# A change to a kernel

A Trainium2 kernel in raw Bass. Each change is traced through the code before it is run; then its result is given, and at the end why.

## The inputs

From the reference program:

~~~python
D_MODEL = 1024
BATCH = 1
SEQ = 512
DEPTH = 2
GRID_W = 64
CTX_LEN = 256
HEAD_DIM = 64
N_MIXERS = 4
GROUP_HEADS = D_MODEL // (N_MIXERS * HEAD_DIM)
GROUP_WIDTH = GROUP_HEADS * HEAD_DIM
KV_HEADS = GROUP_HEADS // 2
KV_WIDTH = KV_HEADS * HEAD_DIM
Q_BLOCK = 128
WINDOW = 128
ROPE_THETA = 10000.0
GLA_DK = HEAD_DIM // 2
GLA_KW = GROUP_HEADS * GLA_DK
GLA_GATE_RANK = 16
GLA_GATE_TAU = 16.0
GLA_CHUNK = 64
MLSTM_CHUNK = 64
D_FF = 4 * D_MODEL
N_MOD = 6
EPS = 1e-6
NEG = -1e30
IN_SPLITS = (GROUP_WIDTH, KV_WIDTH, KV_WIDTH,
             GROUP_WIDTH, KV_WIDTH, KV_WIDTH,
             GLA_KW, GLA_KW, GROUP_WIDTH, GROUP_WIDTH, 2 * GLA_GATE_RANK,
             GROUP_WIDTH, GROUP_WIDTH, GROUP_WIDTH, GROUP_WIDTH,
             2 * GROUP_HEADS, 2 * GROUP_HEADS)
IN_WIDTH = sum(IN_SPLITS)
kernel_name = 'hybrid_parallel_heads_dit_block'
_drawn_inputs = setup_inputs
def setup_inputs(seed: int = 0) -> dict:
    key = jax.random.key(seed)
    ks = jax.random.split(key, 24)
    f32 = jnp.float32
    nrm = lambda k, shape, s: jax.random.normal(k, shape, f32) * s
    D = D_MODEL
    return {
        'x': nrm(ks[0], (BATCH, SEQ, D), 1.0),
        'c': nrm(ks[1], (BATCH, D), 1.0),
        'ctx': nrm(ks[2], (BATCH, CTX_LEN, D), 1.0),
        'c_ctx': nrm(ks[3], (D,), 1.0),
        'w_mod': nrm(ks[4], (DEPTH, D, N_MOD * D), 0.5 * D ** -0.5),
        'b_mod': nrm(ks[5], (DEPTH, N_MOD * D), 0.02),
        'g_norm1': 1.0 + nrm(ks[6], (DEPTH, D), 0.02),
        'g_norm2': 1.0 + nrm(ks[7], (DEPTH, D), 0.02),
        'w_in': nrm(ks[8], (DEPTH, D, IN_WIDTH), D ** -0.5),
        'g_q_a': 1.0 + nrm(ks[9], (DEPTH, HEAD_DIM), 0.02),
        'g_k_a': 1.0 + nrm(ks[10], (DEPTH, HEAD_DIM), 0.02),
        'g_q_b': 1.0 + nrm(ks[11], (DEPTH, HEAD_DIM), 0.02),
        'g_k_b': 1.0 + nrm(ks[12], (DEPTH, HEAD_DIM), 0.02),
        'sink_b': nrm(ks[13], (DEPTH, GROUP_HEADS), 0.5),
        'w_gla_gate': nrm(ks[14], (DEPTH, 2, GLA_GATE_RANK, GLA_KW), GLA_GATE_RANK ** -0.5),
        'b_gla_gate': nrm(ks[15], (DEPTH, 2, GLA_KW), 0.1),
        'g_gla_out': 1.0 + nrm(ks[16], (DEPTH, HEAD_DIM), 0.02),
        'b_mlstm_i': nrm(ks[17], (DEPTH, 2, GROUP_HEADS), 0.1),
        'b_mlstm_f': 3.0 + nrm(ks[18], (DEPTH, 2, GROUP_HEADS), 0.5),
        'g_mlstm_out': 1.0 + nrm(ks[19], (DEPTH, HEAD_DIM), 0.02),
        'w_out': nrm(ks[20], (DEPTH, D, D), D ** -0.5),
        'w_mlp1': nrm(ks[21], (DEPTH, D, D_FF), D ** -0.5),
        'w_mlp2': nrm(ks[22], (DEPTH, D_FF, D), D_FF ** -0.5),
    }
def setup_inputs(seed=0):
    import zlib
    import numpy as np
    out = dict(_drawn_inputs(seed))
    spreads = {}
    factors = {'g_norm1': 6.718,
     'g_norm2': 4.381,
     'g_q_a': 8.0,
     'g_k_a': 8.0,
     'g_q_b': 8.0,
     'g_k_b': 8.0,
     'sink_b': 8.0,
     'b_gla_gate': 8.0,
     'g_gla_out': 8.0,
     'b_mlstm_i': 64.0,
     'g_mlstm_out': 64.0}
    for name, (base, spread) in spreads.items():
        noise = np.random.default_rng([zlib.crc32(name.encode()), seed]).standard_normal(out[name].shape)
        drawn = base * np.exp(spread * noise) if base else spread * noise
        out[name] = __import__('jax').numpy.asarray(drawn.astype(out[name].dtype))
    for name, factor in factors.items():
        out[name] = (out[name] * factor).astype(out[name].dtype)
    return out
~~~

## The kernel

This version passes the check below. Parts that the changes do not touch are left out, as marked.

~~~python
import numpy as np
import concourse.bass as bass
from concourse import mybir
F32 = mybir.dt.float32
F32R = mybir.dt.float32r
BF16 = mybir.dt.bfloat16
U8 = mybir.dt.uint8
ALU = mybir.AluOpType
ACT = mybir.ActivationFunctionType
AX_X = mybir.AxisListType.X
P = 128
D_MODEL = 1024
SEQ = 512
CTX = 256
T = SEQ + CTX
DEPTH = 2
GRID_W = 64
HD = 64
KD = D_MODEL // P
TILES = T // P
LAT_TILES = SEQ // P
GLA_DK = 32
GATE_RANK = 16
GLA_TAU = 16.0
# ... lines 25 to 30 left out
IN_SLOTS = 12
# ... lines 32 to 37 left out
FEATS = 13
ONE_RAW = LAYER_SLOTS + 2
G_OF = (0, 0, 1, 2, 2, 3)
GATE_SLOT = 7
Q_FEATS = (0, 1, 3, 4, 6, 8, 9)
ORDER = ((4, 5, 0, 1, 2, 3), (5, 4, 3, 2, 1, 0))
# ... lines 44 to 47 left out
C_SEL = C_SIN + SEQ
# ... lines 49 to 66 left out
    def add(self, k=1):
        self.n += k
        return self.at(0)
# ... lines 70 to 80 left out
def build(nc, x_in, ctx_in, w_big, w_mod, vecs, consts, gla_gate, rows, out):
    def place(name, off, shape, dt=F32):
        return nc.alloc_sbuf_tensor_at(name, [P] + list(shape), dt, offset=off)
    base = (nc.sbuf_base + 63) // 64 * 64
    cur = [base]
    def keep(name, shape, dt=F32):
        size = int(np.prod(shape)) * {F32: 4, F32R: 4, BF16: 2, U8: 1}[dt]
        off = cur[0]
        cur[0] += (size + 31) // 32 * 32
        return place(name, off, shape, dt)
    xT = keep("xT", [KD, T])
    raw = [keep(f"raw{r}", [KD, WC]) for r in range(2)]
# ... lines 93 to 99 stand in the diff
    m_right = keep("m_right", [P], BF16)
    p_after = keep("p_after", [P], BF16)
    p_before = keep("p_before", [P], BF16)
    vcol = [keep("vcol0", [V_ALL]), keep("vcol1", [LV])]
    cs = keep("cs", [KD, 2])
    modt = [keep(f"modt{l}", [2 * 48]) for l in range(DEPTH)]
    gs = keep("gs", [KD, 2])
    mod_acc_at = cur[0]
# ... lines 108 to 115 left out
    es = keep("es", [2, 4])
    psum_e = keep("psum_e", [2, 4])
    rs = keep("rs", [2, 4])
    dex = keep("dex", [2, TILES])
    mp = keep("mp", [TILES])
# ... lines 121 to 127 stand in the diff
    cos = cst[:, C_COS:C_COS + SEQ]
    sin = cst[:, C_SIN:C_SIN + SEQ]
    sel = cst[:, C_SEL:C_SEL + 8]
    hm8 = cst[:, C_HM:C_HM + 8]
    TB = T * 4
    RH = cur[0]
    RS = RH + KD * TB
    RU = RS + KD * TB
    RV = RU + 16 * TB
# ... lines 137 to 150 left out
    tmp = [place(f"tmp{i}", RV + i * TB, [T]) for i in range(8)]
    ft = [None] * FEATS
    v_ab = place("v_ab", RU + 6 * TB, [TILES, 256])
    for i in range(6):
        ft[i] = place(f"ft{i}", RU + i * TB, [T])
    for i in range(6, FEATS):
        ft[i] = place(f"ft{i}", RU + (i + 2) * TB, [T])
    SPARE = RU + 15 * TB
    vd1 = place("vd1", RV, [TILES, 4, 65])
    sig_r = place("sig_r", RV + 6 * 260 * 4, [TILES, 256])
    vc = place("vc", RV + 6 * 260 * 4, [TILES, 256])
    ro = place("ro", RV + 6 * 516 * 4, [TILES, 512])
    yT_hi = place("yT_hi", RU, [KD, T], F32R)
    yT_lo = place("yT_lo", RU + KD * TB, [KD, T], F32R)
# ... lines 165 to 170 stand in the diff
    prob = [place(f"prob{i}", RS + i * TB, [T]) for i in range(2)]
    probT = [place(f"probT{i}", RS + (2 + i) * TB, [T]) for i in range(2)]
# ... lines 173 to 179 stand in the diff
    ktc = [place(f"ktc{d}", RU + (2 + d) * TB, [T]) for d in range(2)]
    umask = place("umask", RU + 7 * TB, [2, 256])
    HT = 3 * P
    sacc = place("sacc", RU, [3, 4, P])
    eqk = [place(f"eqk{b}", RU + (2 + b) * TB, [2, HT]) for b in range(2)]
    qbd = [place(f"qbd{b}", RU + (4 + 2 * b) * TB, [3, 4, P]) for b in range(2)]
# ... lines 186 to 197 stand in the diff
    o += 2080
    t1 = place("t1", o, [2, 4, 65])
# ... lines 200 to 209 stand in the diff
        return ps[:, b * 512 + a:b * 512 + a + n]
    def pair(g, a=0, n=1024):
        return bank(2 * (g % 2), a, n)
    S = {}
    def sem(name):
        if name not in S:
            S[name] = nc.alloc_semaphore(name)
        return S[name]
    def cols(j, n=1):
        return slice(j * P, (j + n) * P)
    def bc(ap, n):
        return ap.unsqueeze(2).to_broadcast([ap.shape[0], ap.shape[1], n])
# ... lines 222 to 254 left out
    def n_q(l):
        return T if l < DEPTH - 1 else SEQ
# ... lines 257 to 265 left out
    with blk:
# ... lines 267 to 341 left out
            def T_(name):
                return c.setdefault(name, Tally())
# ... lines 344 to 389 left out
        def _(act):
# ... lines 391 to 393 left out
            def T_(name):
                return c.setdefault(name, Tally())
# ... lines 396 to 417 left out
            def step(ins):
                ins.then_inc(sem("act_step"), 1)
                act.wait_ge(sem("act_step"), own.add())
# ... lines 421 to 428 left out
            def norm(l, which, n_t, x_total):
# ... lines 430 to 449 left out
                for k in range(KD):
# ... lines 451 to 458 left out
                    nc.scalar.activation(h_hi[:, k, 0:n_t], tmp[4 + k % 2][:, 0:n_t],
                                         ACT.Copy).then_inc(sem("h_hi_ready"), 1)
# ... lines 461 to 463 left out
            def in_proj(l):
                scale = {6: GLA_DK ** -0.5, 10: HD ** -0.5, 11: HD ** -0.5}
                for s in range(IN_SLOTS):
                    w = l * LAYER_SLOTS + s
                    for m in range(2):
                        g = 2 * s + m
                        if g < FEATS:
                            n = n_q(l) if g in Q_FEATS else T
                            act.wait_ge(sem("big_done"), big.add())
                            if g == 12:
                                ins = nc.scalar.activation(ft[g][:], pair(g, 0, T), ACT.Identity,
                                                           bias=lvec(l, LV_GB), scale=1.0)
                            else:
                                ins = nc.scalar.activation(ft[g][:, 0:n], pair(g, 0, n), ACT.Copy,
                                                           scale=scale.get(g, 1.0))
# ... lines 479 to 490 stand in the diff
                for i, n in enumerate(n_i):
                    nc.scalar.activation(rab[:, i, 0:n], ft[i][:, 0:n], ACT.Square).then_inc(sem("sqab_ready"), 1)
                for i, n in enumerate(n_i):
                    act.wait_ge(sem("msab_ready"), T_("msab").add())
                    nc.scalar.activation(rab[:, i, 0:n], pair(i, 0, n), ACT.Ln, bias=eps[:, 0:1],
                                         scale=1.0 / HD).then_inc(sem("lnab_done"), 1)
                for i, n in enumerate(n_i):
                    act.wait_ge(sem("lnab_done"), T_("lnab").add())
                    nc.scalar.activation(rab[:, i, 0:n], rab[:, i, 0:n], ACT.Exp,
                                         scale=-0.5).then_inc(sem("rab_ready"), 1)
            def attention(l):
# ... lines 502 to 504 left out
                def evac(u):
# ... lines 506 to 511 left out
                    nc.scalar.activation(probT[u % 2][:, 0:len(keys) * P], bank(4, 0, len(keys) * P),
                                         ACT.Copy).then_inc(sem("pt_ready"), 1)
                for u, (m, j, h) in enumerate(units):
# ... lines 515 to 519 left out
                    nc.scalar.activation(prob[u % 2][:, 0:T - lo], pair(u, lo, T - lo), ACT.Exp,
                                         bias=nb[:, jj % 2, h:h + 1], scale=HD ** -0.5,
                                         accum_out=psum_e[:, jj % 2, h:h + 1]).then_inc(sem("exp_done"), 1)
                    if m == 1 and h == 3:
                        nc.scalar.activation(es[:, jj % 2, :], se[:, jj % 2, :],
                                             ACT.Exp).then_inc(sem("es_ready"), 1)
                    if u >= 1:
                        evac(u - 1)
                evac(n - 1)
                T_("nb").add(n), T_("tr").add(n), T_("pv").add(n)
            def gla(l):
                for d in range(2):
# ... lines 532 to 538 stand in the diff
                nc.scalar.activation(ex[:], ex[:], ACT.Exp, scale=1.0 / GLA_TAU).then_inc(sem("ex_ready"), 1)
                nc.scalar.activation(dex[:], dex[:], ACT.Exp, scale=1.0 / GLA_TAU).then_inc(sem("ex_ready"), 1)
                for d in range(2):
                    act.wait_ge(sem("kt_done"), T_("kt").add())
                    nc.scalar.activation(ktc[d][:], pair(d, 0, T), ACT.Copy).then_inc(sem("ktc_ready"), 1)
                act.wait_ge(sem("kdec_ready"), T_("kdec").add(2))
                for d in range(2):
                    nc.scalar.activation(ex[:, d, :], bb[d][:], ACT.Exp,
                                         scale=1.0 / GLA_TAU).then_inc(sem("ex_ready"), 1)
                n_lev = [nt for _, nt in halves(l) for _ in range(8)]
                def level_exp(it, nt):
                    b = it % 2
                    act.wait_ge(sem("e_raw"), T_("er").add())
                    nc.scalar.activation(eqk[b][:, :, 0:nt * P], eqk[b][:, :, 0:nt * P], ACT.Exp,
                                         scale=1.0 / GLA_TAU).then_inc(sem("e_ready"), 1)
                def level_blocks(it, j0, nt):
# ... lines 555 to 559 left out
                    src = eqk[b][:, 0, 0:nt * P] if li > 0 else ft[6][:, j0 * P:(j0 + nt) * P]
# ... lines 561 to 565 left out
                for hf, (j0, nt) in enumerate(halves(l)):
# ... lines 567 to 572 left out
                        level_blocks(it, j0, nt)
                    for t in range(nt):
                        act.wait_ge(sem("oc_done"), T_("oc").add())
                        nc.scalar.activation(y[:, j0 + t, 512:768], bank(4 + (j0 + t) % 2, 0, 256),
# ... lines 577 to 597 stand in the diff
                        j = ORDER[d][s]
                        if l == DEPTH - 1 and j >= LAT_TILES:
                            continue
                        act.wait_ge(sem("mb_done"), T_("mb").add())
                        if k >= 4:
                            act.wait_ge(sem("num_done"), T_("num").n + k - 3)
                        for h in range(4):
                            ins = nc.scalar.activation(wb[s % 2][:, d, h, :], bank(d, h * P, P), ACT.Exp,
                                                       bias=col[:, j, 0, d, h:h + 1], scale=-1.0)
# ... lines 607 to 609 left out
            def finish(l):
                nj = TILES if l == 0 else LAT_TILES
                for j in range(nj):
                    nc.scalar.activation(sqy[:, j, :], y[:, j, 512:1024], ACT.Square).then_inc(sem("sqy_ready"), 1)
                act.wait_ge(sem("ms8_ready"), T_("ms8").add())
                step(nc.scalar.activation(ms8[:, 0:nj * 8], ms8[:, 0:nj * 8], ACT.Ln, bias=eps[:, 0:1],
                                          scale=1.0 / HD))
                nc.scalar.activation(ms8[:, 0:nj * 8], ms8[:, 0:nj * 8], ACT.Exp,
                                     scale=-0.5).then_inc(sem("rstd8_ready"), 1)
                for j in range(nj):
                    act.wait_ge(sem("yt_done"), T_("yt").add())
                    nc.scalar.activation(yT_hi[:, :, cols(j)], pair(j).rearrange("p (k t) -> p k t", k=KD),
                                         ACT.Copy).then_inc(sem("yt_hi"), 1)
            def mlp_quarter(l, n_t, w0, i, last):
                def hid_high(m):
                    act.wait_ge(sem("sq2_ready"), T_("sq2").add())
                    nc.scalar.activation(hid_hi[:, m, 0:n_t], tmp[2 + m % 2][:, 0:n_t],
                                         ACT.Copy).then_inc(sem("hid_hi_ready"), 1)
# ... lines 628 to 675 left out
        def _(dve):
            c = {}
            def T_(name):
                return c.setdefault(name, Tally())
            big = Tally()
            own = Tally()
            def step(ins):
                ins.then_inc(sem("dve_step"), 1)
                dve.wait_ge(sem("dve_step"), own.add())
# ... lines 685 to 743 left out
            def norm(l, which, n_t):
# ... lines 745 to 755 left out
                if l == 0 and which == 1:
                    for r in range(2):
                        dve.wait_ge(sem("mod_used"), FIRST_MODS // 2 * (r + 1))
                        v.tensor_copy(mod_rows[0:2, r * 1024:(r + 1) * 1024],
                                      ps[0:2, r * 1024:(r + 1) * 1024]).then_inc(sem("mod_rows_ready"), 1)
                    dve.wait_ge(sem("mod_cols"), 1)
                    v.tensor_tensor(modt[0][:, 0:4 * FIRST_MODS].rearrange("p (m c) -> p m c", c=2),
                                    bank(6, 0, 4 * FIRST_MODS).rearrange("p (m c) -> p m c", c=2),
                                    bc(lvec(0, LV_BMOD, 2 * FIRST_MODS), 2), ALU.add).then_inc(sem("mod_out"), 1)
# ... lines 765 to 768 left out
                def low(k):
                    dve.wait_ge(sem("h_hi_ready"), T_("hhi").add())
                    v.tensor_tensor(h_lo[:, k, 0:n_t], tmp[4 + k % 2][:, 0:n_t], h_hi[:, k, 0:n_t].bitcast(F32),
                                    ALU.subtract).then_inc(sem("h_ready"), 1)
                for k in range(KD):
                    if k >= 2:
                        dve.wait_ge(sem("h_full"), T_("hf").n + k - 1)
# ... lines 776 to 782 left out
                T_("hf").add(KD)
            def in_proj(l):
                for s in range(IN_SLOTS):
                    has_mod = mod_after(l, s) is not None
                    for m in range(2):
# ... lines 788 to 793 stand in the diff
                            gate(l, 1)
                        if g == FEATS:
                            continue
                        big.add()
                        if g < FEATS:
# ... lines 799 to 801 left out
                        src = pair(g, 0, n * 256).rearrange("p (j c) -> p j c", j=n)
# ... lines 803 to 806 left out
                        elif s == GATE_SLOT + 4:
                            dst = vd1[:, j0:j0 + n, :, 0:64]
                            src = pair(g, 0, n * 256).rearrange("p (j h c) -> p j h c", j=n, h=4)
                        else:
                            dst = ro[:, j0:j0 + n, (s - GATE_SLOT) * 256:(s - GATE_SLOT + 1) * 256]
                        v.tensor_copy(dst, src).then_inc(sem("vt_ready"), 1)
# ... lines 813 to 827 stand in the diff
            def prep_ab(l):
                v.tensor_scalar(nsink[:], rowc[:, 0:4], -1.0, None, ALU.mult)
                for m in range(2):
# ... lines 831 to 867 left out
            def attention(l):
# ... lines 869 to 871 left out
                def tile_out(jj):
# ... lines 873 to 880 left out
                    v.tensor_tensor(y[:, j, m * 256:m * 256 + 256].rearrange("p (h c) -> p h c", h=4),
                                    bank(6 + jp, 0, 256).rearrange("p (h c) -> p h c", h=4),
                                    bc(rs[:, jp, :], 64), ALU.mult).then_inc(sem("yab_ready"), 1)
# ... lines 884 to 897 left out
                        normed(l, 3 + u // 2)
                    if h == 2 and u >= 4:
                        tile_out(u // 4 - 1)
# ... lines 901 to 920 stand in the diff
                    last = v.tensor_tensor_scan(bb[1][:, cols(j)][:, ::-1], one, pre[1][:, cols(j)][:, ::-1], 0.0,
                                                ALU.mult, ALU.add)
                step(last)
                ends = [bb[0][:].rearrange("p (j t) -> p j t", t=P)[:, :, P - 1],
                        bb[1][:].rearrange("p (j t) -> p j t", t=P)[:, :, 0]]
                for d in range(2):
                    v.tensor_copy(dex[:, d, :], ends[d])
                    last = v.tensor_tensor(ex[:, d, :].rearrange("p (j t) -> p j t", t=P), bc(ends[d], P),
                                           bb[d][:].rearrange("p (j t) -> p j t", t=P), ALU.subtract)
                last.then_inc(sem("ex_raw"), 1)
                dve.wait_ge(sem("ex_ready"), T_("ex").add(2))
                for d in range(2):
                    v.tensor_tensor(kdec[d][:], kc[:], ex[:, d, :], ALU.mult).then_inc(sem("kdec_ready"), 1)
                for s in range(TILES - 1):
# ... lines 935 to 937 left out
                    for d in range(2):
                        a, b = ORDER[d][s], ORDER[d][s + 1]
                        last = v.scalar_tensor_tensor(snap[:, d, b, :], snap[:, d, a, :], dex[:, d, a:a + 1],
                                                      umask[:, d, :], ALU.mult, ALU.add)
                    last.then_inc(sem("snap_ready"), 1)
                    dve.wait_ge(sem("snap_ready"), T_("snap").add())
                dve.wait_ge(sem("ex_ready"), T_("ex").add(2))
                for d in range(2):
                    v.tensor_tensor(qe[d][:, 0:n_q(l)], qc[:, 0:n_q(l)], ex[:, d, 0:n_q(l)], ALU.mult).then_inc(sem("qe_ready"), 1)
# ... lines 947 to 952 left out
                def decayed_q(it):
                    hf, li, j0, nt = seq[it]
                    if li > 0:
                        e = eqk[it % 2][:, 0, 0:nt * P]
                        dve.wait_ge(sem("e_ready"), T_("er").add())
                        v.tensor_tensor(e, qc[:, j0 * P:(j0 + nt) * P], e, ALU.mult).then_inc(sem("lev_q"), 1)
                def merge(it):
                    hf, li, j0, nt = seq[it]
                    if li == 0 and hf == 1:
                        dve.wait_ge(sem("oc_done"), T_("oc").n + 3)
                    if it >= 1:
                        dve.wait_ge(sem("lev_merged"), T_("mm").n)
                    for t in range(nt):
                        k = T_("mm").n
                        dve.wait_ge(sem("lev_done"), T_("lev").n + T_("mm").add() - T_("mm0").n)
                        v.copy_predicated(sacc[:, t], lmask[:, li, :].unsqueeze(1).to_broadcast([P, 4, P]),
                                          bank(k % 4).rearrange("p (h t) -> p h t", h=4)).then_inc(sem("lev_merged"), 1)
# ... lines 970 to 973 left out
                        merge(it - 1)
                merge(len(seq) - 1)
                n_mm = sum(q[3] for q in seq)
# ... lines 977 to 1036 stand in the diff
                    for d in range(2):
                        j = ORDER[d][s]
                        if s < TILES - 1:
                            if s >= 1:
# ... lines 1041 to 1052 left out
                    for d in range(2):
                        j = ORDER[d][s]
                        if s < TILES - 1:
                            dve.wait_ge(sem("ud_done"), T_("ud").add())
                            for p_ in range(2):
                                last = v.scalar_tensor_tensor(
                                    cst_d[:, d, nxt, p_, :], cst_d[:, d, cur_, p_, :], dcb[:, 2 * d + p_, j:j + 1],
                                    bank(d, p_ * 65, 65), ALU.mult, ALU.add)
                            last.then_inc(sem("state_ready"), 1)
# ... lines 1062 to 1183 left out
        def _(pe):
            c = {}
            def T_(name):
                return c.setdefault(name, Tally())
# ... lines 1188 to 1238 left out
            def feature_group(g, r, m, mov, n_t, ready=None):
                spans = [(0, SEQ)] + ([(SEQ, T)] if n_t == T else [])
                for k in range(KD):
                    if ready is not None:
                        pe.wait_ge(ready[0], ready[1] + k + 1)
                    for q, (w, hl) in enumerate(passes(r)):
                        for a, b in spans:
                            ins = mm(pair(g, a, b - a), w[:, k, m * P:(m + 1) * P], mov[hl][:, k, a:b],
                                     start=(k == 0 and q == 0), stop=(k == KD - 1 and q == 2))
# ... lines 1248 to 1257 stand in the diff
                    r = wts.n % 2
                    pe.wait_ge(sem("lo_ready"), wts.add())
                    for m in range(2):
                        g = 2 * s + m
                        if g == FEATS:
                            continue
                        if 2 <= g <= FEATS + 1:
                            pe.wait_ge(sem("ft_ready"), ft0 + min(g - 1, FEATS))
# ... lines 1266 to 1269 left out
                        if g == 0:
                            feature_pair(0, r, (h_hi, h_lo), n_q(l), (sem("h_ready"), h0))
                        elif g == 1:
                            continue
# ... lines 1274 to 1279 stand in the diff
                                    for q, (w, hl) in enumerate(passes(r)):
                                        ins = mm(pair(g, (j - j0) * 256, 256), (h_hi, h_lo)[hl][:, k, cols(j)],
                                                 w[:, k, :], start=(k == 0 and q == 0),
# ... lines 1283 to 1287 left out
            def prep_ab(l):
# ... lines 1289 to 1296 left out
                def turn(i):
                    pe.wait_ge(sem("gswap_ready"), T_("gsw").add())
                    mm(bank(4 + i % 4), gswap[:], ft[i][:, 0:SEQ], start=True, stop=True).then_inc(sem("rot_done"), 1)
# ... lines 1300 to 1355 left out
            def gla(l):
# ... lines 1357 to 1376 left out
                for hf, (j0, nt) in enumerate(halves(l)):
                    for li in range(8):
# ... lines 1379 to 1382 left out
                        for t in range(nt):
# ... lines 1384 to 1387 left out
                            mm(bank(k % 4), kk, qbd[b][:, t], start=True, stop=True).then_inc(sem("lev_done"), 1)
                            T_("mm").add()
                    pe.wait_ge(sem("lev_merged"), T_("mg").n + T_("mm").n - T_("mm0").n)
# ... lines 1391 to 1408 left out
            def mlstm(l):
                for a, n in ((0, 4), (4, 2)):
                    for j in range(a, a + n):
                        for p_ in range(2):
                            ins = nc.tensor.transpose(pair(a // 4, (j - a) * 256 + p_ * P, P),
# ... lines 1414 to 1435 stand in the diff
                    outs = [d for d in range(2) if not (l == DEPTH - 1 and ORDER[d][s] >= LAT_TILES)]
                    if s >= 1:
                        pe.wait_ge(sem("state_ready"), st0 + 2 * s)
                    for d in outs:
                        j = ORDER[d][s]
                        mk = (p_after, p_before)[d]
# ... lines 1442 to 1448 stand in the diff
                        for p_ in range(2):
                            ins = mm(bank(2 + d, p_ * 256, 256), ft[10 + p_][:, cols(j)],
                                     qdb[:, 2 * p_:2 * p_ + 2, cols(j)], start=True, stop=True)
                        ins.then_inc(sem("qk_done"), 1)
                    if s < TILES - 1:
                        for d in range(2):
# ... lines 1455 to 1458 left out
                            for h in range(4):
                                hf = h % 2
# ... lines 1461 to 1587 left out
    gates = -np.ones(P, dtype=np.int64)
# ... lines 1589 to 1611 left out
    col = (t % GRID_W).astype(np.float32)
# ... lines 1613 to 1665 left out
~~~

## The check

Each version is built for the chip and then run in the instruction-level simulator with its race detector on. The run must end, and the outputs must be finite and agree with the reference within bounds. A version can fail by a data race, a semaphore race, a deadlock, NaN or inf, wrong values, a read of memory that it has not written, or a refusal by the build. The simulator fills memory that was never written with NaN and refuses most reads of bytes that still belong to an earlier tile.

## Change 1, to the kernel above

~~~diff
--- before.py
+++ after.py
@@ -93,7 +93,7 @@
     w_hi = [keep(f"w_hi{r}", [KD, WC], F32R) for r in range(2)]
     w_lo = [keep(f"w_lo{r}", [KD, WC], F32R) for r in range(2)]
     cst = keep("cst", [C_KEEP])
-    ones = keep("ones", [P])
+    ones = keep("ones", [1])
     lmask = keep("lmask", [8, P], U8)
     ident_b = keep("ident_b", [P], BF16)
     m_left = keep("m_left", [P], BF16)
@@ -121,7 +121,7 @@
     mend = keep("mend", [TILES])
     dec = keep("dec", [TILES])
     dcb = keep("dcb", [4, TILES])
-    ms8 = keep("ms8", [TILES * 8])
+    col = keep("col", [TILES, 2, 4, 4])
     ident = cst[:, C_IDENT:C_IDENT + P]
     block = cst[:, C_BLOCK:C_BLOCK + P]
     swap = cst[:, C_SWAP:C_SWAP + P]
@@ -165,6 +165,7 @@
     hid_hi = place("hid_hi", RU, [KD, T], F32R)
     hid_lo = place("hid_lo", RU + KD * TB, [KD, T], F32R)
     gswap = place("gswap", mod_acc_at, [P])
+    ms8 = place("ms8", mod_acc_at + 512, [TILES * 8])
     rab = place("rab", RS, [6, T])
     kb1 = [place(f"kb1_{m}", RS + (6 + m) * TB, [T]) for m in range(2)]
     rt = [place(f"rt{i}", RH + i * 2048, [SEQ]) for i in range(8)]
@@ -173,7 +174,7 @@
     bb = [place(f"bb{d}", RS + d * TB, [T]) for d in range(2)]
     snap = place("snap", RS + 2 * TB, [2, TILES, 256])
     qe = [place(f"qe{d}", RS + (6 + d) * TB, [T]) for d in range(2)]
-    ls = place("ls", RU, [3, T])
+    ls = place("ls", RU, [2, T])
     pre = [place(f"pre{d}", RU + (3 + d) * TB, [T]) for d in range(2)]
     ex = place("ex", RU + 5 * TB, [2, T])
     kdec = [place(f"kdec{d}", RU + d * TB, [T]) for d in range(2)]
@@ -186,12 +187,7 @@
     kl = [place(f"kl{b}", SPARE + b * HT * 4, [HT]) for b in range(2)]
     qdb = place("qdb", RS, [4, T])
     ktd = place("ktd", RS + 4 * TB, [TILES, 256])
-    fcum = place("fcum", RS + 6 * TB, [T])
-    mrun = place("mrun", RS + 7 * TB, [T])
-    arow = place("arow", RU, [T])
-    r1 = place("r1", RU + TB, [T])
-    r2 = place("r2", RU + 2 * TB, [T])
-    o = RU + 3 * TB
+    o = RU
     wb = [place(f"wb{b}", o + b * 4096, [2, 4, P]) for b in range(2)]
     o += 8192
     vw = place("vw", o, [2, 4, 65])
@@ -200,10 +196,12 @@
     t2 = place("t2", o + 2080, [2, 4, 65])
     hh = place("hh", o + 4160, [2, 4, 64])
     cst_d = place("cst_d", o + 6208, [2, 2, 2, 65])
-    col = place("col", o + 8288, [TILES, 2, 4, 4])
-    dd = place("dd", o + 9056, [2, 4])
-    rd = place("rd", o + 9088, [2, 4])
-    assert o + 9120 <= RU + 10 * TB
+    dd = place("dd", o + 8288, [2, 4])
+    rd = place("rd", o + 8320, [2, 4])
+    assert o + 8352 <= RU + 10 * TB
+    lsf = place("lsf", SPARE, [T])
+    r1 = place("r1", RV, [T])
+    r2 = place("r2", RV + TB, [T])
     sqy = place("sqy", RS, [TILES, 512])
     ps = nc.alloc_psum_tensor("ps", [P, 4096], F32)
     def bank(b, a=0, n=512):
@@ -479,12 +477,24 @@
                             ins.then_inc(sem("ft_ready"), 1)
                         elif g > FEATS:
                             big.add()
+                    if s == GATE_SLOT:
+                        act.wait_ge(sem("absf_ready"), l + 1)
+                        step(nc.scalar.activation(lsf[64:128, :], lsf[64:128, :], ACT.Exp))
+                        nc.scalar.activation(lsf[64:128, :], lsf[64:128, :], ACT.Ln,
+                                             bias=1.0).then_inc(sem("softplusf_ready"), 1)
+                    if s == GATE_SLOT + 3:
+                        act.wait_ge(sem("r_raw"), l + 1)
+                        nc.scalar.activation(r1[64:128, :], r1[64:128, :], ACT.Exp).then_inc(sem("r_ready"), 1)
+                        nc.scalar.activation(r2[:], r2[:], ACT.Exp).then_inc(sem("r_ready"), 1)
+                        nc.scalar.activation(dec[:], dec[:], ACT.Exp).then_inc(sem("r_ready"), 1)
                     if s in (GATE_SLOT + 1, GATE_SLOT + 2):
                         which, nj = s - GATE_SLOT - 1, n_q(l) // P
                         src = ro[:, 0:nj, which * 256:(which + 1) * 256]
                         act.wait_ge(sem("vt_ready"), 10 * l + 2 * (which + 1))
-                        nc.scalar.activation((sig_r[:, 0:nj, :], src)[which], src, ACT.Exp,
-                                             scale=-1.0).then_inc(sem("gate_exp"), 1)
+                        e = (sig_r[:, 0:nj, :], src)[which]
+                        step(nc.scalar.activation(e, src, ACT.Exp, scale=-1.0))
+                        step(nc.scalar.activation(e, e, ACT.Ln, bias=1.0))
+                        nc.scalar.activation(e, e, ACT.Exp, scale=-1.0).then_inc(sem("sigmoid_ready"), 1)
                     split_hi(w + 2)
             def prep_ab(l):
                 n_i = [n_q(l) if i in Q_FEATS else T for i in range(6)]
@@ -532,7 +542,7 @@
                     act.wait_ge(sem("pre_done"), T_("pre").add())
                     nc.scalar.activation(pre[d][:], pair(d, 0, T), ACT.Identity, bias=lvec(l, LV_BG + d),
                                          scale=1.0).then_inc(sem("pre_ready"), 1)
-                act.wait_ge(sem("abs_ready"), T_("abs").add(3))
+                act.wait_ge(sem("abs_ready"), T_("abs").add(2))
                 step(nc.scalar.activation(ls[:], ls[:], ACT.Exp))
                 nc.scalar.activation(ls[:], ls[:], ACT.Ln, bias=1.0).then_inc(sem("softplus_ready"), 1)
                 act.wait_ge(sem("ex_raw"), T_("exr").add())
@@ -577,21 +587,15 @@
                                              ACT.Copy).then_inc(sem("yc_ready"), 1)
                 T_("lev").add(sum(n_lev))
             def mlstm(l):
-                act.wait_ge(sem("qdb_zero"), T_("qz").add())
+                for a, n in ((0, 4), (4, 2)):
+                    act.wait_ge(sem("kd_done"), T_("kd").add())
+                    nc.scalar.activation(ktd[:, a:a + n, :], pair(a // 4, 0, n * 256).rearrange(
+                        "p (j c) -> p j c", j=n), ACT.Copy).then_inc(sem("ktd_ready"), 1)
                 for p_ in range(2):
                     for hf in range(2):
                         rr = slice(64 * hf, 64 * hf + 64)
                         nc.scalar.activation(qdb[rr, 2 * p_ + hf, 0:n_q(l)], ft[8 + p_][rr, 0:n_q(l)],
                                              ACT.Copy).then_inc(sem("qdb_ready"), 1)
-                for a, n in ((0, 4), (4, 2)):
-                    act.wait_ge(sem("kd_done"), T_("kd").add())
-                    nc.scalar.activation(ktd[:, a:a + n, :], pair(a // 4, 0, n * 256).rearrange(
-                        "p (j c) -> p j c", j=n), ACT.Copy).then_inc(sem("ktd_ready"), 1)
-                act.wait_ge(sem("r_raw"), T_("rr").add())
-                nc.scalar.activation(r1[64:128, :], r1[64:128, :], ACT.Exp).then_inc(sem("r_ready"), 1)
-                nc.scalar.activation(r2[:], r2[:], ACT.Exp).then_inc(sem("r_ready"), 1)
-                nc.scalar.activation(dec[:], dec[:], ACT.Exp).then_inc(sem("r_ready"), 1)
-                act.wait_ge(sem("col_ready"), T_("col").add())
                 k = 0
                 for s in range(TILES):
                     for d in range(2):
@@ -788,6 +792,8 @@
                         g = 2 * s + m
                         if has_mod:
                             mod_sum(m)
+                        if m == 0 and s >= GATE_SLOT:
+                            mlstm_gates(l, s - GATE_SLOT)
                         if m == 0 and s == GATE_SLOT + 1:
                             gate(l, 0)
                         if m == 0 and s == GATE_SLOT + 2:
@@ -813,15 +819,73 @@
                     if has_mod:
                         mod_out(0, mod_after(l, s))
                 v.memset(vd1[:, :, :, 64:65], 1.0)
+            def mlstm_gates(l, part):
+                gates = ft[12]
+                R, F = slice(0, 36), slice(64, 100)
+                def tt(ap):
+                    return ap.rearrange("p (j t) -> p j t", t=P)
+                if part == 0:
+                    dve.wait_ge(sem("ft_ready"), FEATS * (l + 1))
+                    f = gates[64:128, :]
+                    v.scalar_tensor_tensor(lsf[64:128, :], f, -1.0, f, ALU.mult, ALU.min).then_inc(sem("absf_ready"), 1)
+                    v.memset(r1[:], 0.0)
+                    v.memset(r2[:], 0.0)
+                    v.memset(mp[:], 0.0)
+                    v.memset(mend[:], 0.0)
+                    step(v.memset(dec[:], 0.0))
+                elif part == 1:
+                    dve.wait_ge(sem("softplusf_ready"), l + 1)
+                    f = gates[64:128, :]
+                    step(v.scalar_tensor_tensor(f, f, 0.0, lsf[64:128, :], ALU.min, ALU.subtract))
+                    one = ones[64:68, 0:1].to_broadcast([4, P])
+                    one1 = ones[96:100, 0:1].to_broadcast([4, P])
+                    for j in range(TILES):
+                        f0, f1 = gates[64:68, cols(j)], gates[96:100, cols(j)][:, ::-1]
+                        v.tensor_tensor_scan(f0, one, f0, 0.0, ALU.mult, ALU.add)
+                        last = v.tensor_tensor_scan(f1, one1, f1, 0.0, ALU.mult, ALU.add)
+                    step(last)
+                elif part in (2, 3):
+                    if part == 2:
+                        step(v.tensor_tensor(r1[R, :], gates[R, :], gates[F, :], ALU.subtract))
+                    for s in range(TILES // 2 * (part - 2), TILES // 2 * (part - 1)):
+                        for d in range(2):
+                            j = ORDER[d][s]
+                            r = slice(32 * d, 32 * d + 4)
+                            a_, m_ = r1[r, cols(j)], gates[r, cols(j)]
+                            if d == 1:
+                                a_, m_ = a_[:, ::-1], m_[:, ::-1]
+                            last = v.tensor_tensor_scan(m_, a_, a_, mp[r, j:j + 1], ALU.max, ALU.max)
+                        step(last)
+                        if s < TILES - 1:
+                            for d in range(2):
+                                j, jn = ORDER[d][s], ORDER[d][s + 1]
+                                r = slice(32 * d, 32 * d + 4)
+                                f = slice(64 + 32 * d, 68 + 32 * d)
+                                e = j * P + (P - 1 if d == 0 else 0)
+                                last = v.tensor_tensor(mp[r, jn:jn + 1], gates[f, e:e + 1], gates[r, e:e + 1], ALU.add)
+                            step(last)
+                if part == 3:
+                    v.tensor_copy(mend[0:4, :], tt(gates[0:4, :])[:, :, P - 1])
+                    step(v.tensor_copy(mend[32:36, :], tt(gates[32:36, :])[:, :, 0]))
+                    v.tensor_tensor(tt(r1[64:100, :]), tt(r1[R, :]), bc(mend[R, :], P), ALU.subtract)
+                    v.tensor_tensor(tt(r2[R, :]), bc(mp[R, :], P), tt(gates[R, :]), ALU.subtract)
+                    v.scalar_tensor_tensor(r2[64:100, :], gates[F, :], -1.0, gates[R, :], ALU.mult, ALU.subtract)
+                    v.tensor_tensor(dec[R, :], mp[R, :], mend[R, :], ALU.subtract).then_inc(sem("r_raw"), 1)
+                elif part == 4:
+                    for q in range(2):
+                        dve.wait_ge(sem("r_trans"), T_("rtr").add())
+                        v.tensor_copy(col[:, :, q, :, :], bank(4, 0, T).rearrange(
+                            "p (j a b) -> p j a b", j=TILES, a=4)[:, :, :, 0:4]).then_inc(sem("col_ready"), 1)
+                    dve.wait_ge(sem("dec_done"), T_("decd").add())
+                    v.tensor_copy(dcb[:], bank(7, 0, 24).rearrange("p (a j) -> p a j",
+                                                                   a=4)).then_inc(sem("dcb_ready"), 1)
             def gate(l, which):
                 nj = n_q(l) // P
                 half = ro[:, 0:nj, which * 256:(which + 1) * 256]
                 e = (sig_r[:, 0:nj, :], half)[which]
                 gain = rowc[:, 4 + 256 * which:260 + 256 * which].unsqueeze(1).to_broadcast([P, nj, 256])
                 dve.wait_ge(sem("lay_landed"), 32 * (l + 1))
-                dve.wait_ge(sem("gate_exp"), T_("gexp").add())
-                step(v.tensor_scalar(e, e, 1.0, None, ALU.add))
-                step(v.reciprocal(e, e))
+                dve.wait_ge(sem("sigmoid_ready"), T_("sig").add())
                 if which == 0:
                     step(v.tensor_tensor(half, half, e, ALU.mult))
                 v.tensor_tensor(half, half, gain, ALU.mult).then_inc(sem("gate_ready"), 1)
@@ -901,20 +965,16 @@
                 tile_out(len(units) // 4 - 1)
                 T_("sc").add(len(units)), T_("pv").add(len(units)), T_("exp").add(len(units))
             def gla(l):
-                qc, kc, gates = ft[6], ft[7], ft[12]
+                qc, kc = ft[6], ft[7]
                 for d in range(2):
                     dve.wait_ge(sem("pre_ready"), T_("pre").add())
                     v.scalar_tensor_tensor(ls[:, d, :], pre[d][:], -1.0, pre[d][:], ALU.mult,
                                            ALU.min).then_inc(sem("abs_ready"), 1)
-                v.scalar_tensor_tensor(ls[:, 2, :], gates[:], -1.0, gates[:], ALU.mult,
-                                       ALU.min).then_inc(sem("abs_ready"), 1)
                 v.memset(snap[:, 0, ORDER[0][0], :], 0.0)
                 v.memset(snap[:, 1, ORDER[1][0], :], 0.0)
                 dve.wait_ge(sem("softplus_ready"), T_("sp").add())
                 for d in range(2):
                     step(v.scalar_tensor_tensor(pre[d][:], pre[d][:], 0.0, ls[:, d, :], ALU.min, ALU.subtract))
-                step(v.scalar_tensor_tensor(gates[64:128, :], gates[64:128, :], 0.0, ls[64:128, 2, :],
-                                            ALU.min, ALU.subtract))
                 one = ones[:, 0:1].to_broadcast([P, P])
                 for j in range(TILES):
                     v.tensor_tensor_scan(bb[0][:, cols(j)], one, pre[0][:, cols(j)], 0.0, ALU.mult, ALU.add)
@@ -977,60 +1037,11 @@
                 T_("lev").add(n_mm)
                 T_("oc").add(sum(nt for _, nt in halves(l)))
             def mlstm(l):
-                gates = ft[12]
-                v.memset(qdb[:], 0.0).then_inc(sem("qdb_zero"), 1)
-                v.memset(cst_d[:], 0.0)
-                v.memset(mrun[:], 0.0)
-                v.memset(r1[:], 0.0)
-                v.memset(r2[:], 0.0)
-                v.memset(mp[:], 0.0)
-                v.memset(mend[:], 0.0)
-                v.memset(dec[:], 0.0)
-                step(v.memset(fcum[:], 0.0))
-                one = ones[64:68, 0:1].to_broadcast([4, P])
-                one1 = ones[96:100, 0:1].to_broadcast([4, P])
-                for j in range(TILES):
-                    v.tensor_tensor_scan(fcum[0:4, cols(j)], one, gates[64:68, cols(j)], 0.0, ALU.mult, ALU.add)
-                    last = v.tensor_tensor_scan(fcum[32:36, cols(j)][:, ::-1], one1, gates[96:100, cols(j)][:, ::-1],
-                                                0.0, ALU.mult, ALU.add)
-                step(last)
-                R = slice(0, 36)
-                step(v.tensor_tensor(arow[R, :], gates[R, :], fcum[R, :], ALU.subtract))
-                for s in range(TILES):
-                    for d in range(2):
-                        j = ORDER[d][s]
-                        r = slice(32 * d, 32 * d + 4)
-                        a_, m_ = arow[r, cols(j)], mrun[r, cols(j)]
-                        if d == 1:
-                            a_, m_ = a_[:, ::-1], m_[:, ::-1]
-                        last = v.tensor_tensor_scan(m_, a_, a_, mp[r, j:j + 1], ALU.max, ALU.max)
-                    step(last)
-                    if s < TILES - 1:
-                        for d in range(2):
-                            j, jn = ORDER[d][s], ORDER[d][s + 1]
-                            r = slice(32 * d, 32 * d + 4)
-                            e = j * P + (P - 1 if d == 0 else 0)
-                            last = v.tensor_tensor(mp[r, jn:jn + 1], fcum[r, e:e + 1], mrun[r, e:e + 1], ALU.add)
-                        step(last)
-                mr = mrun[:].rearrange("p (j t) -> p j t", t=P)
-                v.tensor_copy(mend[0:4, :], mr[0:4, :, P - 1])
-                step(v.tensor_copy(mend[32:36, :], mr[32:36, :, 0]))
-                def tt(ap):
-                    return ap.rearrange("p (j t) -> p j t", t=P)
-                v.tensor_copy(r1[R, :], arow[R, :])
-                v.tensor_tensor(tt(r1[64:100, :]), tt(arow[R, :]), bc(mend[R, :], P), ALU.subtract)
-                v.tensor_tensor(tt(r2[R, :]), bc(mp[R, :], P), tt(mrun[R, :]), ALU.subtract)
-                v.scalar_tensor_tensor(r2[64:100, :], fcum[R, :], -1.0, mrun[R, :], ALU.mult, ALU.subtract)
-                v.tensor_tensor(dec[R, :], mp[R, :], mend[R, :], ALU.subtract).then_inc(sem("r_raw"), 1)
-                for q in range(2):
-                    dve.wait_ge(sem("r_trans"), T_("rtr").add())
-                    last = v.tensor_copy(col[:, :, q, :, :], pair(q, 0, T).rearrange(
-                        "p (j a b) -> p j a b", j=TILES, a=4)[:, :, :, 0:4])
-                last.then_inc(sem("col_ready"), 1)
-                dve.wait_ge(sem("dec_done"), T_("decd").add())
-                v.tensor_copy(dcb[:], bank(4, 0, 24).rearrange("p (a j) -> p a j", a=4)).then_inc(sem("dcb_ready"), 1)
-                dve.wait_ge(sem("dcb_ready"), T_("dcb").add())
-                dve.wait_ge(sem("col_ready"), T_("col").add())
+                for h in range(4):
+                    a = 64 - 64 * (h % 2)
+                    v.memset(qdb[a:a + 64, h, 0:n_q(l)], 0.0)
+                v.memset(cst_d[:], 0.0).then_inc(sem("qdb_zero"), 1)
+                dve.wait_ge(sem("qdb_zero"), l + 1)
                 seen = set()
                 for s in range(TILES):
                     cur_, nxt = s % 2, (s + 1) % 2
@@ -1248,10 +1259,28 @@
                 ins.then_inc(sem("big_done"), 1)
             def norm_sum(n_t):
                 pe.wait_ge(sem("acc_added"), T_("acc").add(KD - 1))
-                ins = mm(bank(4), ones[:], tmp[2][:, 0:SEQ], start=True, stop=True)
+                all_ones = ones[:, 0:1].to_broadcast([P, P])
+                ins = mm(bank(4), all_ones, tmp[2][:, 0:SEQ], start=True, stop=True)
                 if n_t == T:
-                    ins = mm(bank(5, 0, CTX), ones[:], tmp[2][:, SEQ:T], start=True, stop=True)
+                    ins = mm(bank(5, 0, CTX), all_ones, tmp[2][:, SEQ:T], start=True, stop=True)
                 ins.then_inc(sem("ms_ready"), 1)
+            def gate_columns(q):
+                if q == 0:
+                    pe.wait_ge(sem("r_ready"), T_("r").add(3))
+                else:
+                    pe.wait_ge(sem("col_ready"), T_("r").n // 3 * 2 - 1)
+                for j in range(TILES):
+                    ins = nc.tensor.transpose(bank(4, j * P, P), (r1, r2)[q][:, cols(j)], ident)
+                ins.then_inc(sem("r_trans"), 1)
+                if q == 1:
+                    for d in range(2):
+                        for p_ in range(2):
+                            for hf in range(2):
+                                h = 4 * d + 2 * p_ + hf
+                                a = 7 * 512 + (2 * d + p_) * TILES
+                                ins = mm(ps[64 * hf:64 * hf + 64, a:a + TILES], sel[:, h:h + 1].to_broadcast([P, 64]),
+                                         dec[:], start=True, stop=True)
+                    ins.then_inc(sem("dec_done"), 1)
             def in_proj(l):
                 ft0, vt0, h0 = T_("ft").n, T_("vt").n, T_("h").n
                 for s in range(IN_SLOTS):
@@ -1274,6 +1303,8 @@
                         elif g < FEATS:
                             feature_group(g, r, m, (h_hi, h_lo), n_q(l) if g in Q_FEATS else T)
                         else:
+                            if s == IN_SLOTS - 1:
+                                gate_columns(m)
                             j0, n = token_tiles(l, s, m)
                             for j in range(j0, j0 + n):
                                 for k in range(KD):
@@ -1414,22 +1445,8 @@
                                                       ft[10 + p_][:, cols(j)], ident)
                     ins.then_inc(sem("kd_done"), 1)
                 pe.wait_ge(sem("ktd_ready"), T_("ktd").add(2))
-                pe.wait_ge(sem("r_ready"), T_("r").add(3))
-                for q in range(2):
-                    for j in range(TILES):
-                        ins = nc.tensor.transpose(pair(q, j * P, P), (r1, r2)[q][:, cols(j)], ident)
-                    ins.then_inc(sem("r_trans"), 1)
-                for d in range(2):
-                    for p_ in range(2):
-                        for hf in range(2):
-                            h = 4 * d + 2 * p_ + hf
-                            a = 4 * 512 + (2 * d + p_) * TILES
-                            ins = mm(ps[64 * hf:64 * hf + 64, a:a + TILES], sel[:, h:h + 1].to_broadcast([P, 64]),
-                                     dec[:], start=True, stop=True)
-                ins.then_inc(sem("dec_done"), 1)
                 pe.wait_ge(sem("qdb_ready"), T_("qdb").add(4))
-                pe.wait_ge(sem("col_ready"), T_("col").add())
-                pe.wait_ge(sem("dcb_ready"), T_("dcb").add())
+                pe.wait_ge(sem("qdb_zero"), l + 1)
                 st0 = T_("st").n
                 for s in range(TILES):
                     cur_ = s % 2
@@ -1442,7 +1459,7 @@
                         mm(bank(d), ident_b[:], mk[:].unsqueeze(1).to_broadcast([P, 4, P]), start=True, stop=False)
                         for h in range(4):
                             ins = mm(bank(d, h * P, P), sel[:, 4 * d + h:4 * d + h + 1].to_broadcast([P, P]),
-                                     mrun[:, cols(j)], start=False, stop=(h == 3))
+                                     ft[12][:, cols(j)], start=False, stop=(h == 3))
                         ins.then_inc(sem("mb_done"), 1)
                         if T_("pk").n >= 1:
                             pe.wait_ge(sem("p_ready"), T_("pr").n)
~~~

### Trace

1. The hunks, in order.
 - `ones` shrinks from 512 bytes to 4 (32 padded). `ms8` (192 bytes) moves to `mod_acc_at + 512`. `col` (768 bytes) becomes a kept buffer.
 - `ls` drops to `[2, T]`. `fcum`, `mrun` and `arow` disappear. The mlstm scratch starts at `RU`. `lsf` goes to `SPARE`, `r1` to `RV`, `r2` to `RV + TB`.
 - ACT in `in_proj`: softplus on `lsf` at slot 7, sigmoid by Exp/Ln/Exp at slots 8 and 9, Exp of `r1`, `r2`, `dec` at slot 10. `abs_ready` counts 2.
 - ACT in `mlstm`: `ktd` before `qdb`; the waits on `qdb_zero`, `r_raw` and `col_ready` go.
 - DVE: `mlstm_gates` parts 0 to 4 at slots 7 to 11, updating `ft[12]` in place. The gate recipe loses its add and reciprocal. `mlstm` clears only half of each `qdb` head.
 - PE: broadcast `ones`, `gate_columns` in slot 11 on banks 4, 5 and 7, and `ft[12]` in place of `mrun`.

2. Space. Kept bytes change by -480 - 192 + 768 = +96. The full total cannot be formed, because lines 108 to 115 and several widths are left out. The extent of the region at `mod_acc_at` is also unseen, so `ms8` cannot be checked there. The scratch at `RU` ends at 8192 + 2080 + 8352 = 18624 bytes, below the asserted 30720.

3. `ones`. PE now takes `ones[:, 0:1].to_broadcast([P, P])` as stationary operand: step 0, 128 columns, the same value 1 on each partition. Dim 0 still steps one row, so the product is unchanged.

4. ACT and DVE counts in `in_proj`, layer 0. DVE part 0 waits `ft_ready` >= 13, reached after ACT evacuates g = 12 in slot 6. It raises `absf_ready` to 1; ACT waits 1 at slot 7 and raises `softplusf_ready` to 1, and DVE part 1 waits 1 at slot 8. ACT at slot 8 waits `vt_ready` >= 2, from g = 14 and 15, then raises `sigmoid_ready`, which `gate(l, 0)` waits on. Slot 9 repeats this with 4 and 2. No cycle forms. Since exp(-ln(1 + exp(-x))) is the sigmoid, the values agree.

5. Slot 11: do `r1` and `r2` survive until they are read? `vd1` occupies `RV` to `RV` + 6240 and covers both. DVE runs part 4 at m = 0 before it evacuates g = 22, and part 4 waits `r_trans` 1 and then 2. PE raises 1 before its g = 22 matmuls. It raises 2 at m = 1 after `col_ready` >= 3 // 3 * 2 - 1 = 1; in layer 1 it is 6 // 3 * 2 - 1 = 3. Both transposes therefore precede the `vd1` write, and the second transpose into banks 4 and 5 follows the first copy out. What mod work places in banks 4 to 7 then is in left-out lines.

6. `qdb` halves. For h = 0 DVE clears rows 64:128 and ACT fills rows 0:64; for h = 1 the rows swap, and 2 and 3 repeat this. PE waits `qdb_ready` for 4 more and `qdb_zero` >= l + 1. Every byte PE reads is written, and the two writers are disjoint.

7. Moved scratch against gla. `cst_d` at `RU` + 16480 overlaps `qbd`. DVE has waited `lev_done` for the last level product before `mlstm`, so PE has finished reading `qbd`. `wb` overlaps `sacc` and is written only after `mb_done`, which PE raises after its gla work.

8. Removed DVE waits on `col_ready` and `dcb_ready`. The copies in part 4 lie before all of attention and gla. DVE completes in order, and many `step` waits on `dve_step` by later instructions follow, so the copies have completed before `mlstm` reads them.

9. `ft[12]` as moving operand. PE contracts over all 128 partitions with a column of `sel`. Rows other than the running maxima are now finite gate numbers instead of zeros, so a one-hot `sel` would discard them. gla's gate products also read `ft[12]` after rows 64:128 became log-sigmoids. Whether the low-rank features sit in those rows depends on lines 1589 to 1611, which are left out.

10. Operand legality of part 1. `scalar_tensor_tensor(f, f, 0.0, lsf[64:128, :], ...)` has both inputs at partition 64. The scans pair `ones[64:68]` with `gates[64:68]` and `ones[96:100]` with `gates[96:100]`. These starts match.

11. Operand legality of part 2. The first new instruction is `v.tensor_tensor(r1[R, :], gates[R, :], gates[F, :], ALU.subtract)` with `R, F = slice(0, 36), slice(64, 100)`. Both inputs are SBUF tensors, one starting at partition 0 and the other at 64. "VectorE: DVE Perf Modes" in the Trainium skill says the compiler back end compares the start partitions of the SBUF inputs of `tensor_tensor` and `scalar_tensor_tensor` and refuses unequal ones with NCC_IBIR297. Does the removed code have the same mix? It read `gates[R, :], fcum[R, :]`, both from 0. Its scans wrote the rows from 64 and 96 into `fcum` at 0 and 32; only the output changed quadrant. That shift is gone, so the question stays open as a fault.

12. The same fault elsewhere. `v.tensor_tensor(mp[r, jn:jn + 1], gates[f, e:e + 1], gates[r, e:e + 1], ALU.add)` with d = 0 reads from 64 and 0; with d = 1 from 96 and 32. It is emitted for s = 0 to 4, so ten times per layer. In part 3, `scalar_tensor_tensor(r2[64:100, :], gates[F, :], -1.0, gates[R, :], ...)` reads from 64 and 0. The `r1[64:100]` line reads `r1[R]` and `mend[R]`, both from 0, and only its output moves.

13. Weighing. The waits traced form no cycle, and the aliases at `RV` and `RU` are closed by `r_trans`, `lev_done` and `mb_done`. The unseen mod banks, gate row layout and `ms8` extent are only possibilities. The operand mismatch stands on printed lines, is independent of any schedule, and is met when the kernel is built, before the simulator runs. The forecast is a refusal by the build at the subtraction of `gates[F, :]` from `gates[R, :]`.

Verdict before the run: the build refuses it (chance of passing: 8 in 100).

### Result

The version passed the check.

## Why change 1 passed

A near version read memory that it had not written, or went out of bounds:

~~~text
RuntimeError: Attempt to read data for sbuf tensor v_ab_118 (id: 75) accessed memory that's potentially conflicting with
  - col_186 (line 83, 
~~~

From that version to this one:

~~~diff
--- before.py
+++ after.py
@@ -94,5 +94,5 @@
     w_lo = [keep(f"w_lo{r}", [KD, WC], F32R) for r in range(2)]
     cst = keep("cst", [C_KEEP])
-    ones = keep("ones", [P])
+    ones = keep("ones", [1])
     lmask = keep("lmask", [8, P], U8)
     ident_b = keep("ident_b", [P], BF16)
@@ -122,5 +122,5 @@
     dec = keep("dec", [TILES])
     dcb = keep("dcb", [4, TILES])
-    ms8 = keep("ms8", [TILES * 8])
+    col = keep("col", [TILES, 2, 4, 4])
     ident = cst[:, C_IDENT:C_IDENT + P]
     block = cst[:, C_BLOCK:C_BLOCK + P]
@@ -166,4 +166,5 @@
     hid_lo = place("hid_lo", RU + KD * TB, [KD, T], F32R)
     gswap = place("gswap", mod_acc_at, [P])
+    ms8 = place("ms8", mod_acc_at + 512, [TILES * 8])
     rab = place("rab", RS, [6, T])
     kb1 = [place(f"kb1_{m}", RS + (6 + m) * TB, [T]) for m in range(2)]
@@ -196,8 +197,7 @@
     hh = place("hh", o + 4160, [2, 4, 64])
     cst_d = place("cst_d", o + 6208, [2, 2, 2, 65])
-    col = place("col", o + 8288, [TILES, 2, 4, 4])
-    dd = place("dd", o + 9056, [2, 4])
-    rd = place("rd", o + 9088, [2, 4])
-    assert o + 9120 <= RU + 10 * TB
+    dd = place("dd", o + 8288, [2, 4])
+    rd = place("rd", o + 8320, [2, 4])
+    assert o + 8352 <= RU + 10 * TB
     lsf = place("lsf", SPARE, [T])
     r1 = place("r1", RV, [T])
@@ -1260,7 +1260,8 @@
             def norm_sum(n_t):
                 pe.wait_ge(sem("acc_added"), T_("acc").add(KD - 1))
-                ins = mm(bank(4), ones[:], tmp[2][:, 0:SEQ], start=True, stop=True)
+                all_ones = ones[:, 0:1].to_broadcast([P, P])
+                ins = mm(bank(4), all_ones, tmp[2][:, 0:SEQ], start=True, stop=True)
                 if n_t == T:
-                    ins = mm(bank(5, 0, CTX), ones[:], tmp[2][:, SEQ:T], start=True, stop=True)
+                    ins = mm(bank(5, 0, CTX), all_ones, tmp[2][:, SEQ:T], start=True, stop=True)
                 ins.then_inc(sem("ms_ready"), 1)
             def gate_columns(q):
~~~

The weakest place is the lifetime of `col`. DVE now fills it in `mlstm_gates` part 4 during `in_proj`, but `mlstm` reads it only after attention and gla. Both of those use the scratch above `RU`.

In the near version, `col = place("col", o + 8288, [TILES, 2, 4, 4])` with o = `RU` + 10272 covers `RU` + 18560 to `RU` + 19328. `v_ab` covers `RU` + 18432 to `RU` + 24576, so all 768 bytes of `col` lie inside it. The message names exactly this pair: a read of `v_ab` meets bytes of `col`. The reader is likely attention, but the message is cut off before it names one. `qbd[1]`, also at `RU` + 18432, would later overwrite `col` too (not run separately).

`col = keep("col", [TILES, 2, 4, 4])` gives it bytes outside the reused region. `dd` and `rd` still overlap `v_ab`, at `RU` + 18560 and `RU` + 18592, but they belong to the `mlstm` phase, when `v_ab` is no longer needed.

Order also holds. PE waits `col_ready` for the first copy before it can raise `mb_done`, and ACT waits for `mb_done` before it reads `col[:, j, 0, ...]`. The rule is the stated check: most reads of bytes that still belong to another tensor are refused.

The trace in hindsight. Steps 11 to 13 went wrong. They forecast a build refusal at `v.tensor_tensor(r1[R, :], gates[R, :], gates[F, :], ALU.subtract)`, with a chance of passing of 8 in 100. The operand starts, 0 and 64, were read correctly. The page on VectorE does say that the compiler back end refuses them with NCC_IBIR297, and this check did not, so page and result disagree. The printed code shows no accepted example of such a mix. What was assumed is that this check enforces that rule.

The same page's hang model was not applied. Under it this instruction is followed by the wait in `step`. The `mp` additions and the `r2[64:100, :]` line are each followed by a held instruction, so the model predicts no hang. The check builds each version for the chip, and that build accepted this one; whether it includes the compiler back end's test of start partitions is not shown.

Step 2 counted `col` as kept but never asked why; at the new `o` it would start at `RU` + 18560, inside `v_ab`, which shows the reason. Its range before the change, `RU` + 27776 to `RU` + 28544, misses `v_ab` but lies inside `ft[7]`, which gla reads. Step 6 closed the removed ACT wait on `qdb_zero` by disjoint halves only. It left out that `kd_done`, raised by PE after its gla work, now stands before ACT's writes over the old `RS` tensors. The other numbers hold.

To carry over. When a change moves the write of a buffer into an earlier phase, compare its byte range with every tensor live until its last read. Treat a documented refusal by the compiler back end as strong evidence about that compiler, not as proof that this check's build applies it.
